# A change to a kernel

A Trainium2 kernel in raw Bass. Each change is traced through the code before it is run; then its result is given, and at the end why.

## The inputs

From the reference program:

~~~python
D_MODEL = 2048
BATCH = 1
SEQ = 256
DEPTH = 1
N_HEADS = 8
HEAD_DIM = 128
ATTN_DIM = N_HEADS * HEAD_DIM
IDX_HEADS = 16
IDX_DIM = 64
TOPK_MAX = 256
Q_BLOCK = 128
NUM_BUCKETS = 32
MAX_DISTANCE = 128
CONV_CH = 1024
CONV_WIDTH = 31
D_FF = 5632
FFN_RES_WEIGHT = 0.5
EPS = 1e-6
IN_SPLITS = (ATTN_DIM,
             ATTN_DIM,
             ATTN_DIM,
             IDX_HEADS * IDX_DIM,
             IDX_DIM,
             IDX_HEADS,
             2 * CONV_CH,
             2 * D_MODEL)
IN_DIM = int(sum(IN_SPLITS))
IN_OFFSETS = tuple(int(o) for o in np.cumsum(IN_SPLITS)[:-1])
kernel_name = "hybrid_dsa_conformer_gated_macaron"
_drawn_inputs = setup_inputs
def setup_inputs(seed: int = 0) -> dict:
    key = jax.random.key(seed)
    ks = iter(jax.random.split(key, 32))
    f32 = jnp.float32
    def w(shape, fan_in):
        return jax.random.normal(next(ks), (DEPTH,) + shape, f32) * fan_in ** -0.5
    def gain(n):
        return 1.0 + 0.05 * jax.random.normal(next(ks), (DEPTH, n), f32)
    def small(n, s=0.02):
        return s * jax.random.normal(next(ks), (DEPTH, n), f32)
    x = jax.random.normal(next(ks), (BATCH, SEQ, D_MODEL), f32)
    rel_bias = 0.5 * jax.random.normal(next(ks), (NUM_BUCKETS, N_HEADS), f32)
    return {
        "x": x,
        "rel_bias": rel_bias,
        "ffn1_pre_g": gain(D_MODEL),
        "ffn1_wg": w((D_MODEL, D_FF), D_MODEL),
        "ffn1_wu": w((D_MODEL, D_FF), D_MODEL),
        "ffn1_wd": w((D_FF, D_MODEL), D_FF),
        "ffn1_post_g": gain(D_MODEL),
        "mix_pre_g": gain(D_MODEL),
        "w_in": w((D_MODEL, IN_DIM), D_MODEL),
        "b_gate": small(2 * D_MODEL, 0.1),
        "w_o": w((ATTN_DIM, D_MODEL), ATTN_DIM),
        "conv_dw": w((CONV_WIDTH, CONV_CH), CONV_WIDTH),
        "conv_dw_b": small(CONV_CH),
        "conv_ln_g": gain(CONV_CH),
        "conv_ln_b": small(CONV_CH),
        "w_pw2": w((CONV_CH, D_MODEL), CONV_CH),
        "w_out": w((D_MODEL, D_MODEL), D_MODEL),
        "mix_post_g": gain(D_MODEL),
        "ffn2_pre_g": gain(D_MODEL),
        "ffn2_wg": w((D_MODEL, D_FF), D_MODEL),
        "ffn2_wu": w((D_MODEL, D_FF), D_MODEL),
        "ffn2_wd": w((D_FF, D_MODEL), D_FF),
        "ffn2_post_g": gain(D_MODEL),
    }
def setup_inputs(seed=0):
    import zlib
    import numpy as np
    out = dict(_drawn_inputs(seed))
    spreads = {}
    factors = {'conv_ln_b': 4.273, 'ffn2_post_g': 3.581}
    for name, (base, spread) in spreads.items():
        noise = np.random.default_rng([zlib.crc32(name.encode()), seed]).standard_normal(out[name].shape)
        drawn = base * np.exp(spread * noise) if base else spread * noise
        out[name] = __import__('jax').numpy.asarray(drawn.astype(out[name].dtype))
    for name, factor in factors.items():
        out[name] = (out[name] * factor).astype(out[name].dtype)
    return out
~~~

## The kernel

This version passes the check below. Parts that the changes do not touch are left out, as marked.

~~~python
import numpy as np
import concourse.bass as bass
from concourse import mybir
from contextlib import ExitStack
P = 128
D = 2048
SEQ = 256
TT = SEQ // P
KT = D // P
FF = 5632
FT = FF // P
CW = 512
EPS = 1e-6
HEADS, HD = 8, 128
IH, IDIM = 16, 64
# ... lines 16 to 21 left out
RING = 4
SK = 2
BLK = D // CW
KB = CW // P
NH = 2 * BLK
# ... lines 27 to 30 left out
TAKEN = -3.0e30
# ... lines 32 to 35 left out
GLU_AT = KI_AT + IDIM + IH
GATE_AT = GLU_AT + 2 * CONV
NSMALL = IDIM + IH
# ... lines 39 to 45 stand in the diff
    plan += [(f"qk{i}", 8, i % 2) for i in range(6)]
    plan += [(f"v{i}", 8, i) for i in range(2)]
    plan += [(f"gc{i}", 8, i % 2) for i in range(BLK)]
    plan += [(f"pw{i}", 4, i % 2) for i in range(BLK)]
# ... lines 50 to 56 stand in the diff
        if buf is not None:
# ... lines 58 to 63 stand in the diff
    f32, f32r = mybir.dt.float32, mybir.dt.float32r
    ALU, ACT, AX = mybir.AluOpType, mybir.ActivationFunctionType, mybir.AxisListType
    ctx = ExitStack()
    with ctx:
        at = [nc.sbuf_base + (-nc.sbuf_base) % 64]
        WORD = 2048
        def sb(name, shape, dt=f32, over=None):
            size = 4 * int(np.prod(shape[1:]))
            size += -size % 32
            off = at[0] if over is None else over
            if over is None:
                at[0] += size
            return nc.alloc_sbuf_tensor_at(name, shape, dt, offset=off), off
        ident, _ = sb("ident", [P, P])
        mean_w, _ = sb("mean_w", [P, P])
        vec, _ = sb("vec", [P, 80])
        fsq, _ = sb("fsq", [P, TT, BLK])
        stat, _ = sb("stat", [P, 56])
        minus_half, _ = sb("minus_half", [P, 1])
        at[0] += -at[0] % WORD
        res, _ = sb("res", [P, TT, D])
        act_hi, o_act = sb("act_hi", [P, NH, TT, 2, P], f32r)
        act_lo, _ = sb("act_lo", [P, NH, TT, 2, P], f32r)
        fout, _ = sb("fout", [P, NH, TT, HW], over=o_act)
        raw, _ = sb("raw", [P, RING, SK * CW])
# ... lines 89 to 105 stand in the diff
        conv_out, o_cout = sb("conv_out", [P, CT, SEQ])
        qi_t, o_qi = sb("qi_t", [P, IH // 2, SEQ])
        ki_t, _ = sb("ki_t", [P, 2, SEQ])
        q_t, o_q = sb("q_t", [P, HEADS, SEQ])
        k_t, _ = sb("k_t", [P, HEADS, SEQ])
        v_n, _ = sb("v_n", [P, TT, HEADS * HD])
        bias, _ = sb("bias", [P, HEADS, SPAN])
# ... lines 113 to 115 left out
        addmask, _ = sb("addmask", [P, SPAN])
        p_t, o_pt = sb("p_t", [P, 2, SPAN])
        rel_rows, _ = sb("rel_rows", [HEADS, RELS])
        assert at[0] <= h_end, at[0]
        squares, _ = sb("squares", [P, CT, SEQ], over=o_cin)
        conv_hi, _ = sb("conv_hi", [P, CT, SEQ], f32r, over=o_cin)
        conv_lo, _ = sb("conv_lo", [P, CT, SEQ], f32r, over=o_cout)
        attn_hi, _ = sb("attn_hi", [P, HEADS, SEQ], f32r, over=o_qi)
        attn_lo, _ = sb("attn_lo", [P, HEADS, SEQ], f32r, over=o_gpost)
        mix_hi, _ = sb("mix_hi", [P, KT, SEQ], f32r, over=o_q)
        mix_lo, _ = sb("mix_lo", [P, KT, SEQ], f32r, over=o_q + KT * SEQ * 4)
        relu_d, _ = sb("relu_d", [P, 2, 2 * SEQ], over=o_sg)
        logit = [sb("logit0", [P, SPAN], over=o_score)[0], sb("logit1", [P, SPAN], over=o_work)[0]]
        ln_rstd, _ = sb("ln_rstd", [P, 1, SEQ], over=o_pt)
        chan, _ = sb("chan", [P, 2, SEQ], over=o_pt + 4 * SEQ)
        ki_pad, _ = sb("ki_pad", [P, TT, 2, P], over=o_pt)
        small_t, _ = sb("small_t", [NSMALL, SEQ], over=o_pt + 4 * TT * 2 * P)
# ... lines 133 to 141 stand in the diff
        def k_tile(operand, kt, t):
            if operand is act_hi or operand is act_lo:
                return operand[:, kt // 2, t, kt % 2, :]
            return operand[:, kt, t * P:(t + 1) * P]
        def sem(name):
# ... lines 147 to 153 stand in the diff
        consts_ready, vec_loaded = sem("consts_ready"), sem("vec_loaded")
# ... lines 155 to 161 stand in the diff
        zeros_ready, mixrows_full = sem("zeros_ready"), sem("mixrows_full")
        tr_psum, tr_evicted = sem("tr_psum"), sem("tr_evicted")
        kiwi_evicted = sem("kiwi_evicted")
        glu_ready = sem("glu_ready")
        bias_out, bias_full = sem("bias_out"), sem("bias_full")
        conv_tap = sem("conv_tap")
        ln_psum, ln_centred, ln_squares, ln_scaled, convf_ready, convhi_ready, convlo_ready = (
            sem("ln_psum"), sem("ln_centred"), sem("ln_squares"), sem("ln_scaled"), sem("convf_ready"),
            sem("convhi_ready"), sem("convlo_ready"))
        ln_var, ln_std = sem("ln_var"), sem("ln_std")
        chan_summed = sem("chan_summed")
        dots_ready, relu_ready, score_added, score_masked, sel_ready, mask_ready = (
            sem("dots_ready"), sem("relu_ready"), sem("score_added"), sem("score_masked"),
            sem("sel_ready"), sem("mask_ready"))
        logit_psum, max_ready, exp_ready, prob_ready, pt_psum, pt_ready, pv_psum, athi_ready, atlo_ready = (
            sem("logit_psum"), sem("max_ready"), sem("exp_ready"), sem("prob_ready"), sem("pt_psum"),
            sem("pt_ready"), sem("pv_psum"), sem("athi_ready"), sem("atlo_ready"))
        bgate_full, gate_ready = [sem("bgate_full0"), sem("bgate_full1")], sem("gate_ready")
        mixed_ready, mixed_psum, mixhi_ready, mixlo_ready = sem("mixed_ready"), sem("mixed_psum"), sem("mixhi_ready"), sem("mixlo_ready")
        ROOT_OF_PHASE = [1, 2 + TT, 3 + 2 * TT]
# ... lines 182 to 187 left out
        PRE = [0, KT, 2 * KT]
        DWB, LNG, LNB = 3 * KT, 3 * KT + CT, 3 * KT + 2 * CT
        NVEC = 3 * KT + 3 * CT
        RSTD, RPOST, TMP, MX, NMX, RSUM, RINV, MAX8 = 0, 2, 4, 8, 12, 16, 20, 32
        ffn_base = [0, MIX_END]
# ... lines 193 to 199 stand in the diff
            return w.rearrange("(k p) n -> p k n", p=P)
        def slot_view(t, slot, kts, width):
            return t[:, slot, 0:kts * width].rearrange("p (k n) -> p k n", n=width)
        block = ctx.enter_context(nc.Block())
        @block.sync
        def _(sp):
            def load(j, src, slabs_done, kts=SK, width=CW, wait=True):
                if wait:
                    sp.wait_ge(lo_ready, slabs_done)
                sp.dma_start(slot_view(raw, j % RING, kts, width), src).then_inc(raw_full[j % RING], 16)
            XT_BEFORE = {0: (0, 1), 1: (1, 2), 2: (2, 3), 3: (3, 5), 4: (5, 7), 5: (7, 8)}
            X_BEFORE = [9, 10, 11, 12]
            def load_xt(a, b):
                for h in range(a, b):
                    sp.dma_start(x_t[:, h], x_tiles[:, h]).then_inc(xt_full[h], 16)
            def load_x(b):
                xv = x.rearrange("(t p) n -> p t n", p=P)
                sp.dma_start(res[:, :, b * CW:(b + 1) * CW], xv[:, :, b * CW:(b + 1) * CW]).then_inc(x_full[b], 16)
            def ffn(f):
                base = ffn_base[f]
                def up(it):
                    for j in range(UP_SLABS):
                        if f == 0 and isinstance(it, int):
                            if j in XT_BEFORE:
                                load_xt(*XT_BEFORE[j])
                            if j in X_BEFORE:
                                load_x(X_BEFORE.index(j))
# ... lines 227 to 235 stand in the diff
                        n = DOWN_SLABS * o + j
                        load(n, rows(w_down[f])[:, j * SK:(j + 1) * SK, o * CW:(o + 1) * CW], down0 + n - RING + 1)
            def chunk(name, w, col, width=CW, kts=SK):
                n0, slabs, _, _ = MIX[name]
# ... lines 240 to 268 left out
        def _(pool):
# ... lines 270 to 304 left out
            def load_bgate(g):
                col = (D if g < BLK else 0) + (g % BLK) * CW
                if g >= 2:
                    _, _, buf, freed = MIX[gates[g - 2]]
# ... lines 309 to 339 left out
        def _(act):
# ... lines 341 to 343 left out
            def hi(j, done, loads, first=False, kts=SK, width=CW):
                act.wait_ge(raw_full[j % RING], 16 * loads)
                if not first:
                    act.wait_ge(mm_done, done)
                elif j == 0:
                    nc.scalar.activation(whi[:, 0, 0:CW], raw[:, 0, 0:CW], ACT.Copy).then_inc(first_tile, 1)
                    nc.scalar.activation(whi[:, 0, CW:SK * CW], raw[:, 0, CW:SK * CW], ACT.Copy).then_inc(hi_ready, 1)
                    return
                nc.scalar.activation(whi[:, j % RING, 0:kts * width], raw[:, j % RING, 0:kts * width],
                                     ACT.Copy).then_inc(hi_ready, 1)
            def act_hi_half(p, h, a=0, b=TT):
# ... lines 355 to 360 left out
                for k in range(2):
                    kt = 2 * h + k
                    src = x_t[:, h, a:b, k, :] if p == 0 else block_tiles(kt % NH, a, b)
                    ins = nc.scalar.activation(act_hi[:, h, a:b, k, :], src, ACT.Copy,
                                               scale=vec[:, PRE[p] + kt:PRE[p] + kt + 1])
# ... lines 366 to 376 left out
            def start_phase(p, hi_at):
                if p == 0:
                    for h in range(2):
                        act_hi_half(p, h)
                        hi_at(h)
                    hi_at(2)
                    act_hi_half(p, 2)
                    hi_at(3)
                else:
                    chunk_squares(*LAST[p - 1], 0)
                    hi_at(0)
                    act_hi_half(p, 0, 0, 1)
                    act_hi_half(p, 1, 0, 1)
                    hi_at(1)
                    chunk_squares(*LAST[p - 1], 1)
                    act_hi_half(p, 2, 0, 1)
                    hi_at(2)
                    hi_at(3)
                    for h in range(TILED):
                        act_hi_half(p, h, 1, 2)
                act_hi_half(p, 3)
                hi_at(4)
                act_hi_half(p, 4)
                hi_at(5)
                act_hi_half(p, 5)
                hi_at(6)
                act_hi_half(p, 6)
                hi_at(7)
                act_hi_half(p, 7)
            def chunk_squares(done, buf, o, t):
                if t == 0 and o == BLK - 1:
# ... lines 408 to 464 stand in the diff
            def span(name, a, b):
                for j in range(a, b):
                    hi_in(name, j)
            def produced(name):
                n0, slabs, buf, _ = MIX[name]
                act.wait_ge(mm_done, n0 + slabs)
                return buf
            def to_nat(name, use):
# ... lines 473 to 476 left out
                ins.then_inc(acc_free[buf], 1)
# ... lines 478 to 491 left out
            def sigmoid_gate(name, t_out):
                _, _, buf, freed = MIX[name]
                act.wait_ge(acc_free[buf], freed + 1)
                nc.scalar.activation(t_out, t_out, ACT.Sigmoid).then_inc(gate_ready, 1)
            def small_out(i):
                act.wait_ge(tr_psum, i + 1)
                for t in range(TT):
                    src = half(i)[:, 0, t * P:t * P + NSMALL]
                    for a in range(2):
                        nc.scalar.activation(ki_pad[:, t, a, IDIM * a:IDIM * (a + 1)], src[:, 0:IDIM], ACT.Copy,
                                             scale=stat[:, RSTD + t:RSTD + t + 1])
# ... lines 503 to 645 left out
        def _(dve):
            steps = [0]
            def link(ins):
                steps[0] += 1
                ins.then_inc(dve_step, 1)
                dve.wait_ge(dve_step, steps[0])
            def lo(j, ready, kts=SK, width=CW):
                dve.wait_ge(hi_ready, ready)
                n = kts * width
                nc.vector.tensor_tensor(wlo[:, j % RING, 0:n], raw[:, j % RING, 0:n], whi[:, j % RING, 0:n],
                                        ALU.subtract).then_inc(lo_ready, 1)
# ... lines 657 to 688 left out
            def act_lo_half(p, h, a=0, b=TT):
                dve.wait_ge(acthi_ready, half_count(p, h, b - 1))
                for k in range(2):
                    kt = 2 * h + k
                    src = x_t[:, h, a:b, k, :] if p == 0 else block_tiles(kt % NH, a, b)
                    ins = nc.vector.scalar_tensor_tensor(out=act_lo[:, h, a:b, k, :], in0=src,
# ... lines 695 to 701 left out
            def start_phase(p, lo_at):
                add = add_half if p else lambda h: None
# ... lines 704 to 746 left out
            def gain_tile(sub, buf, o, t):
                dve.wait_ge(squared, TT * BLK * sub + TT * o + t + 1)
                return nc.vector.tensor_tensor(fout[:, 2 * o:2 * o + 2, t, :], acc[:, buf, t, :].rearrange("p (h n) -> p h n", n=HW),
                                               gpost[:, o * CW:(o + 1) * CW].rearrange("p (h n) -> p h n", n=HW), ALU.mult)
            def times_gain(sub, buf, o):
                for t in range(TT):
                    ins = gain_tile(sub, buf, o, t)
# ... lines 754 to 795 stand in the diff
            def conv(n):
                for s in range(taps[0], min(taps[0] + n, CT * TAPS)):
                    c, w = s // (2 * TAPS) * 2 + s % 2, s % (2 * TAPS) // 2
                    if s % (2 * TAPS) == 0:
                        dve.wait_ge(tr_evicted, 3 if c < KB else 6)
                    src, dst = conv_in[:, c, w:w + SEQ], conv_out[:, c, :]
                    if w == 0:
                        ins = nc.vector.tensor_scalar(dst, src, dwt[:, c, 0:1], vec[:, DWB + c:DWB + c + 1], ALU.mult, ALU.add)
                    else:
                        dve.wait_ge(conv_tap, s - 1)
                        ins = nc.vector.scalar_tensor_tensor(out=dst, in0=src, scalar=dwt[:, c, w:w + 1], in1=dst,
# ... lines 807 to 809 left out
            def produced(name):
                n0, slabs, buf, _ = MIX[name]
# ... lines 812 to 820 left out
            def glu_mult(i):
                for name in f"gt{i}", f"a{i}":
                    _, _, buf, freed = MIX[name]
                    dve.wait_ge(acc_free[buf], freed + 1)
                nc.vector.tensor_tensor(nat[:], nat[:], sg[:], ALU.mult).then_inc(glu_ready, 1)
            def gate_bias(name, g, dst):
                buf = produced(name)
                dve.wait_ge(bgate_full[g % 2], 16 * (g // 2 + 1))
                for t in range(TT):
                    ins = nc.vector.scalar_tensor_tensor(out=dst[:, t, :], in0=acc[:, buf, t, :], scalar=stat[:, RSTD + t:RSTD + t + 1],
                                                         in1=bgate[:, g % 2, :], op0=ALU.mult, op1=ALU.add)
                ins.then_inc(acc_free[buf], 1)
            def add_scores(u):
                t, n, at0 = (1, SEQ, 0) if u % 2 == 0 else (0, P, SEQ)
                dve.wait_ge(relu_ready, u + 1)
                for a, dst in ((0, score), (1, work)):
                    d, h = dst[:, at0:at0 + n], u // 2 * 2 + a
                    src, w = relu_d[:, u % 2, a * n:(a + 1) * n], small[:, t, IDIM + h:IDIM + h + 1]
                    if u < 2:
                        ins = nc.vector.tensor_scalar(d, src, w, None, ALU.mult)
                    else:
                        dve.wait_ge(score_added, 2 * (u - 2) + a + 1)
                        ins = nc.vector.scalar_tensor_tensor(out=d, in0=src, scalar=w, in1=d, op0=ALU.mult, op1=ALU.add)
# ... lines 844 to 846 left out
            def top8(r):
                parts = ((0, 0, SEQ), (1, SEQ, P))
                src = score if r == 0 else work
# ... lines 850 to 1008 left out
        def _(pe):
            def mm(o, a, b, **kw):
                return nc.tensor.matmul(o, a, b, **kw)
# ... lines 1012 to 1021 left out
            def slab(j, ready, buf, hi_, lo_, first, last, kts=SK, width=CW, opening=False):
                vh, vl = slot_view(whi, j % RING, kts, width), slot_view(wlo, j % RING, kts, width)
                for k in range(kts):
                    kt = first + k
                    o = [acc[:, buf, t, 0:width] for t in range(TT)]
                    if opening and k == 0:
                        pe.wait_ge(first_tile, 1)
                    elif k == opening:
                        pe.wait_ge(hi_ready, ready)
                    for t in range(TT):
                        mm(o[t], k_tile(hi_, kt, t), vh[:, k, :], start=kt == 0, stop=False)
                    for t in range(TT):
                        mm(o[t], k_tile(lo_, kt, t), vh[:, k, :], start=False, stop=False)
                    if k == 0:
                        pe.wait_ge(lo_ready, ready)
                    for t in range(TT):
                        ins = mm(o[t], k_tile(hi_, kt, t), vl[:, k, :], start=False, stop=kt == last)
                ins.then_inc(mm_done, 1)
            def last_slabs(p, args_of):
                for j in range(RING):
                    ins = slab_tile(0, *args_of(j))
                ins.then_inc(tile0_done, 1)
                for j in range(RING):
                    slab_tile(1, *args_of(j)).then_inc(mm_done, 1)
# ... lines 1046 to 1055 stand in the diff
                if h >= BLK:
                    pe.wait_ge(actlo_ready, half_count(p, h - BLK))
                elif a:
                    pe.wait_ge(actlo_ready, half_count(p, h, 0))
                transposed(res[:, :, h * HW:(h + 1) * HW], 2 * h % NH, 2, a, b).then_inc(act_psum, 1)
            def start_phase(p, args_of):
                if p == 0:
                    for j in range(TILED):
                        pe.wait_ge(actlo_ready, half_count(p, j))
                        slab(*args_of(j), opening=j == 0)
                else:
                    act_half(p, 2, 0, 1)
                    for j in range(TILED):
                        if j == TILED - 1:
                            act_half(p, 0, 1, 2)
                            act_half(p, 1, 1, 2)
                        pe.wait_ge(actlo_ready, half_count(p, j, 0))
                        slab_tile(0, *args_of(j))
                    act_half(p, 2, 1, 2)
                    for j in range(TILED):
                        pe.wait_ge(actlo_ready, half_count(p, j, 1))
                        slab_tile(1, *args_of(j)).then_inc(mm_done, 1)
                        if j < 2:
                            act_half(p, 3 + j)
                for j in range(TILED, NH):
                    pe.wait_ge(actlo_ready, half_count(p, j))
                    slab(*args_of(j))
                    if p and j < 6:
# ... lines 1084 to 1120 stand in the diff
                if a == 0:
                    pe.wait_ge(acc_free[buf], freed)
                def args_of(j):
                    return j, n0 + j + 1, buf, hi_, lo_, j * kts, count * kts - 1, kts, width
                ahead = RING if name == f"out{BLK - 1}" else 0
# ... lines 1126 to 1129 left out
            def tr(i, emit):
                if i >= 2:
                    pe.wait_ge(tr_evicted, i - 1)
                emit(KB * (i % 2)).then_inc(tr_psum, 1)
# ... lines 1134 to 1307 left out
~~~

## The check

Each version is built for the chip and then run in the instruction-level simulator with its race detector on. The run must end, and the outputs must be finite and agree with the reference within bounds. A version can fail by a data race, a semaphore race, a deadlock, NaN or inf, wrong values, a read of memory that it has not written, or a refusal by the build. The simulator fills memory that was never written with NaN and refuses most reads of bytes that still belong to an earlier tile. The race detector takes semaphore waits and drains, with what follows from them, as order. Queue order serves between TensorE's matmuls and transposes, except in the row-tile case below; on another engine it does not order a compute instruction's write after an earlier compute instruction's read, whatever the distance. It also counts as data races, when nothing orders them, two engines on one PSUM bank and 32-partition quadrant, reads included; two matmuls from different row tiles of one tiling mode into one bank and quadrant; and two Pool instructions in which different Q7 cores both read or both write the same 16 partitions, the cores being counted from each operand's start partition. A wait on an engine's compute instruction covers its earlier compute instructions. Most reads of SBUF or PSUM bytes last written under another tensor's name are refused, padding included.

## Change 1, to the kernel above

~~~diff
--- before.py
+++ after.py
@@ -39,7 +39,7 @@
 UP_CHUNKS = FF // CW
 UP_SLABS = 2 * KT // SK
 DOWN_SLABS = FT // SK
-FFN_LEFT = UP_CHUNKS + BLK // 2
+FFN_LEFT = [2, 3]
 FFN_SLABS = UP_CHUNKS * UP_SLABS + BLK * DOWN_SLABS
 def mix_chunks():
     plan = [("a0", 8, 0), ("gt0", 8, 1), ("kiwi", 4, None), ("a1", 8, 0), ("gt1", 8, 1)]
@@ -50,7 +50,7 @@
     for i in range(BLK):
         plan += [(f"ga{i}", 8, 0), (f"wo{i}", 4, 1)]
     plan += [(f"out{i}", 8, i % 2) for i in range(BLK)]
-    at, freed, table = FFN_SLABS, [FFN_LEFT, FFN_LEFT], {}
+    at, freed, table = FFN_SLABS, list(FFN_LEFT), {}
     for name, slabs, buf in plan:
         table[name] = (at, slabs, buf, None if buf is None else freed[buf])
         at += slabs
@@ -58,6 +58,13 @@
             freed[buf] += 1
     return table, at, freed
 MIX, MIX_END, MIX_FREED = mix_chunks()
+SEVEN = (1, 3, 5)
+SUMMED = UP_CHUNKS - 1
+DOWN_BUF = (2, 1, 0, 1)
+M1, M5, M6, M7 = range(4)
+C11, C21, C12, C22 = range(4)
+S5, S6, S3, S7 = range(4)
+P_SUM, R_SUM, Z_SUM = range(3)
 def build(nc, x, rel_bias, f1_wg, f1_wu, f1_wd, f1_post, w_in, b_gate, w_o, conv_dw,
           w_pw2, w_out, mix_post, f2_wg, f2_wu, f2_wd, f2_post,
           bucket_rows, x_tiles, columns, bias_scratch, out):
@@ -89,17 +96,29 @@
         whi, _ = sb("whi", [P, RING, SK * CW], f32r)
         wlo, _ = sb("wlo", [P, RING, SK * CW], f32r)
         h_hi, o_h = sb("h_hi", [P, FT, SEQ], f32r)
-        h_lo, _ = sb("h_lo", [P, FT, SEQ], f32r)
+        h_lo, o_hlo = sb("h_lo", [P, FT, SEQ], f32r)
         h_end = at[0]
+        h_f, _ = sb("h_f", [P, FT, SEQ], over=o_hlo)
         gpost, o_gpost = sb("gpost", [P, D])
+        nat, o_nat = sb("nat", [P, TT, CW])
         sg, o_sg = sb("sg", [P, TT, CW])
-        nat, _ = sb("nat", [P, TT, CW])
-        junk, _ = sb("junk", [P, D], over=o_sg)
-        bgate, _ = sb("bgate", [P, 2, CW])
+        junk, _ = sb("junk", [P, D], over=o_nat)
+        bgate, o_bgate = sb("bgate", [P, 2, CW])
+        assert o_bgate == o_sg + 4 * TT * CW
+        comb, _ = sb("comb", [P, 4, CW], over=o_sg)
         small, _ = sb("small", [P, TT, NSMALL])
         dwt, _ = sb("dwt", [P, CT, TAPS])
         assert at[0] <= nc.sbuf_usable_end, at[0]
-        x_t, _ = sb("x_t", [P, NH, TT, 2, P], over=o_h)
+        x_t, _ = sb("x_t", [P, NH, TT, 2, P], over=h_end - 4 * KT * SEQ)
+        at[0] = o_h
+        asum_hi, _ = sb("asum_hi", [P, len(SEVEN), 4, P], f32r)
+        asum_lo, _ = sb("asum_lo", [P, len(SEVEN), 4, P], f32r)
+        asum, _ = sb("asum", [P, len(SEVEN), 4, P])
+        afull, _ = sb("afull", [P, len(SEVEN), TT, 2, P])
+        wsum, _ = sb("wsum", [P, 3, CW])
+        wsum_hi, _ = sb("wsum_hi", [P, 3, CW], f32r)
+        wsum_lo, _ = sb("wsum_lo", [P, 3, CW], f32r)
+        assert at[0] <= o_hlo, at[0]
         at[0] = o_h
         conv_in, o_cin = sb("conv_in", [P, CT, PAD + SEQ])
         at[0] += -at[0] % 512
@@ -133,9 +152,12 @@
         dw_rows, _ = sb("dw_rows", [TAPS, CONV], over=o_gconv)
         onehot, _ = sb("onehot", [BUCKETS, RELS + 1], over=o_gconv + 4096)
         relb, _ = sb("relb", [BUCKETS, HEADS], over=o_gconv + 4096 + 4 * (RELS + 1))
-        acc = ctx.enter_context(nc.psum_tensor("acc", [P, 2, TT, CW], f32))
-        msc = ctx.enter_context(nc.psum_tensor("msc", [P, 4, CW], f32))
-        blocks = msc[:].rearrange("p b (c t) -> p (b c) t", t=SEQ)
+        banks = ctx.enter_context(nc.psum_tensor("banks", [P, 8, CW], f32))
+        acc = banks[:].rearrange("p (b t) n -> p b t n", t=TT)
+        msc = banks[:, 4:8, :]
+        blocks = msc.rearrange("p b (c t) -> p (b c) t", t=SEQ)
+        def spare_blocks(group):
+            return banks[:, 4 * group + M6:4 * group + M7 + 1, :].rearrange("p b (c t) -> p (b c) t", t=SEQ)
         kiwi = msc[0:NSMALL, 1, 0:SEQ]
         def block_tiles(block, a, b):
             return blocks[:, block, a * P:b * P].rearrange("p (t n) -> p t n", n=P)
@@ -147,7 +169,7 @@
             return ctx.enter_context(nc.semaphore(name))
         raw_full = [sem(f"raw_full{i}") for i in range(RING)]
         hi_ready, lo_ready, mm_done = sem("hi_ready"), sem("lo_ready"), sem("mm_done")
-        acc_free = [sem("acc_free0"), sem("acc_free1")]
+        acc_free = [sem("acc_free0"), sem("acc_free1"), sem("acc_free2")]
         x_full = [sem(f"x_full{b}") for b in range(BLK)]
         xt_full = [sem(f"xt_full{h}") for h in range(NH)]
         first_tile = sem("first_tile")
@@ -155,7 +177,12 @@
         res_ready, act_psum, acthi_ready, actlo_ready = sem("res_ready"), sem("act_psum"), sem("acthi_ready"), sem("actlo_ready")
         squared, tile0_done = sem("squared"), sem("tile0_done")
         ssq_ready, root_asked, root_ready = sem("ssq_ready"), sem("root_asked"), sem("root_ready")
-        h_psum, hhi_ready, hlo_ready = sem("h_psum"), sem("hhi_ready"), sem("hlo_ready")
+        h_psum, hf_ready, hhi_ready, hlo_ready = sem("h_psum"), sem("hf_ready"), sem("hhi_ready"), sem("hlo_ready")
+        asum_ready, asumhi_ready, asumlo_ready = sem("asum_ready"), sem("asumhi_ready"), sem("asumlo_ready")
+        wsum_ready, wsumhi_ready, wsumlo_ready, wsum_used = (
+            sem("wsum_ready"), sem("wsumhi_ready"), sem("wsumlo_ready"), sem("wsum_used"))
+        outer_copied, combined, silu_ready, hidden_ready = (
+            sem("outer_copied"), sem("combined"), sem("silu_ready"), sem("hidden_ready"))
         gpost_full = sem("gpost_full")
         stored = sem("stored")
         dve_step = sem("dve_step")
@@ -193,7 +220,17 @@
         freed0 = [[0, 0], MIX_FREED]
         LAST = [(FFN_SLABS, 1, BLK - 1), (MIX_END, MIX["out3"][2], BLK - 1), (MIX_END + FFN_SLABS, 1, BLK - 1)]
         LAST_ADDS = [(0, 2), (2, 4), (4, 6), (6, 7), (7, 8)]
-        LEFT = [[FFN_LEFT, FFN_LEFT], MIX_FREED, [n + FFN_LEFT for n in MIX_FREED]]
+        LEFT = [FFN_LEFT, MIX_FREED, [n + m for n, m in zip(MIX_FREED, FFN_LEFT)]]
+        def seven_before(f, c, i=0):
+            return len(SEVEN) * (SUMMED * f + c - 1) + i
+        def combined_count(f, c, n):
+            return 5 * (SUMMED * f + c - 1) + n
+        def summed_chunks(loop, one):
+            one(1, 1)
+            with loop(1, SUMMED // 2) as k:
+                one(2 * k, 0)
+                one(2 * k + 1, 1)
+            one(SUMMED, 0)
         w_up = [(f1_wg, f1_wu), (f2_wg, f2_wu)]
         w_down = [f1_wd, f2_wd]
         def rows(w):
@@ -227,9 +264,12 @@
                         w, k = rows(w_up[f][j // (UP_SLABS // 2)]), (j % (UP_SLABS // 2)) * SK
                         load(j, w[:, k:k + SK, bass.ts(it, CW)], base + UP_SLABS * it + j - RING + 1,
                              wait=not (f == 0 and isinstance(it, int) and j < RING))
+                def summed(c, group):
+                    for j in range(UP_SLABS):
+                        load(j, rows(w_up[f][j % 2])[:, j // 2 * SK:j // 2 * SK + SK, bass.ts(c, CW)],
+                             base + UP_SLABS * c + j - RING + 1)
                 up(0)
-                with sp.Fori(1, UP_CHUNKS) as it:
-                    up(it)
+                summed_chunks(sp.Fori, summed)
                 down0 = base + UP_CHUNKS * UP_SLABS
                 for o in range(BLK):
                     for j in range(DOWN_SLABS):
@@ -408,57 +448,88 @@
                     act.wait_ge(tile0_done, LAST.index((done, buf, o)) + 1)
                 else:
                     act.wait_ge(mm_done, done)
-                nc.scalar.activation(junk[:, (TT * buf + t) * CW:(TT * buf + t + 1) * CW], acc[:, buf, t, :],
+                col = (TT * (buf % 2) + t) * CW
+                nc.scalar.activation(junk[:, col:col + CW], acc[:, buf, t, :],
                                      ACT.Square, accum_out=fsq[:, t, o:o + 1]).then_inc(squared, 1)
             def down_squares(done, buf, o):
                 for t in range(TT):
                     chunk_squares(done, buf, o, t)
             def ffn(f):
                 base, p = ffn_base[f], 2 * f
-                def up(it, peeled):
+                def up0():
                     def hi_at(j):
-                        hi(j, base + UP_SLABS * it + j - RING + 1, base // RING + UP_SLABS // RING * it + j // RING + 1,
-                           first=f == 0 and peeled and j < RING)
-                    if peeled:
-                        start_phase(p, hi_at)
-                    else:
-                        for j in range(8):
-                            hi_at(j)
+                        hi(j, base + j - RING + 1, base // RING + j // RING + 1, first=f == 0 and j < RING)
+                    start_phase(p, hi_at)
                     for j in range(8, 12):
                         hi_at(j)
-                        if j < 10 and peeled and p:
+                        if j < 10 and p:
                             row_squares(p, j - 8)
-                        if j == 8 and not peeled:
-                            hidden_hi(it - 1)
-                    if peeled and p == 0:
+                    if p == 0:
                         for t in range(TT):
                             hi_at(12 + t)
                             row_squares(p, t)
-                    act.wait_ge(mm_done, base + UP_SLABS * it + 8)
-                    if peeled:
-                        act.wait_ge(root_ready, ROOT_OF_PHASE[p])
-                    else:
-                        act.wait_ge(acc_free[1], freed0[f][1] + it)
+                    act.wait_ge(mm_done, base + 8)
+                    act.wait_ge(root_ready, ROOT_OF_PHASE[p])
                     for t in range(TT):
                         ins = nc.scalar.activation(sg[:, t, :], acc[:, 0, t, :], ACT.Silu, scale=stat[:, RSTD + t:RSTD + t + 1])
                     ins.then_inc(acc_free[0], 1)
-                    for j in range(14 if peeled and p == 0 else 12, 16):
+                    for j in range(14 if p == 0 else 12, 16):
                         hi_at(j)
-                def hidden_hi(chunk):
-                    act.wait_ge(h_psum, UP_CHUNKS * f + chunk + 1)
-                    nc.scalar.activation(h_hi[:, bass.ds(KB * chunk, KB), :], blocks[:, 0:KB, :], ACT.Copy).then_inc(hhi_ready, 1)
-                up(0, True)
-                with act.Fori(1, UP_CHUNKS) as it:
-                    up(it, False)
+                        if j == 14:
+                            for i in range(len(SEVEN)):
+                                act.wait_ge(asum_ready, len(SEVEN) * f + i + 1)
+                                nc.scalar.activation(asum_hi[:, i], asum[:, i], ACT.Copy).then_inc(asumhi_ready, 1)
+                def gate_silu(c):
+                    act.wait_ge(combined, combined_count(f, c, 5))
+                    for t in range(TT):
+                        ins = nc.scalar.activation(comb[:, C11 + t, :], comb[:, C11 + t, :], ACT.Silu, scale=stat[:, RSTD + t:RSTD + t + 1])
+                    ins.then_inc(silu_ready, 1)
+                def hidden_copy(c, group):
+                    act.wait_ge(h_psum, UP_CHUNKS * f + c + 1)
+                    nc.scalar.activation(h_f[:, bass.ds(KB * c, KB), :], spare_blocks(group), ACT.Copy).then_inc(hf_ready, 1)
+                def summed(c, group):
+                    first = isinstance(c, int) and c == 1
+                    for q in range(UP_SLABS // 2):
+                        seven = seven_before(f, c, SEVEN.index(q)) if q in SEVEN else None
+                        for j in 2 * q, 2 * q + 1:
+                            if q in SEVEN and j % 2:
+                                act.wait_ge(wsum_ready, 4 * seven + 1)
+                            hi(j, base + UP_SLABS * c + j - RING + 1, base // RING + UP_SLABS // RING * c + j // RING + 1)
+                        if q in SEVEN:
+                            act.wait_ge(wsum_ready, 4 * seven + 4)
+                            if not (first and f == 0 and q == SEVEN[0]):
+                                act.wait_ge(wsum_used, seven)
+                            nc.scalar.activation(wsum_hi[:], wsum[:], ACT.Copy).then_inc(wsumhi_ready, 1)
+                        if q == 1 and not first:
+                            gate_silu(c - 1)
+                        if q == 6:
+                            act.wait_ge(wsum_used, seven_before(f, c, len(SEVEN)))
+                            if first:
+                                act.wait_ge(acc_free[1], freed0[f][1] + 1)
+                            else:
+                                act.wait_ge(hidden_ready, SUMMED * f + c - 1)
+                            nc.scalar.activation(comb[:, C11, :], banks[:, 4 * (1 - group) + M1, :], ACT.Copy)
+                            nc.scalar.activation(comb[:, C22, :], banks[:, 4 * (1 - group) + M5, :],
+                                                 ACT.Copy).then_inc(outer_copied, 1)
+                    hidden_copy(c - 1, 1 - group)
+                up0()
+                summed_chunks(act.Fori, summed)
                 down0 = base + UP_CHUNKS * UP_SLABS
                 for o in range(BLK):
                     for j in range(DOWN_SLABS):
                         n = DOWN_SLABS * o + j
+                        if o == 0 and j % 2 == 0:
+                            c = j // 2
+                            act.wait_ge(hf_ready, UP_CHUNKS * f + c + 1)
+                            nc.scalar.activation(h_hi[:, KB * c:KB * c + KB, :], h_f[:, KB * c:KB * c + KB, :],
+                                                 ACT.Copy).then_inc(hhi_ready, 1)
                         hi(n, down0 + n - RING + 1, (down0 + n) // RING + 1)
-                        if o == 0 and j == 8:
-                            hidden_hi(UP_CHUNKS - 1)
+                        if o == 0 and j == 3:
+                            gate_silu(SUMMED)
+                        if o == 0 and j == 10:
+                            hidden_copy(SUMMED, 1)
                         if o and j == 3:
-                            down_squares(down0 + DOWN_SLABS * o, (o - 1) % 2, o - 1)
+                            down_squares(down0 + DOWN_SLABS * o, DOWN_BUF[o - 1], o - 1)
             def hi_in(name, j, kts=SK, width=CW):
                 n = MIX[name][0] + j
                 hi(j, n - RING + 1, n // RING + 1, kts=kts, width=width)
@@ -754,42 +825,105 @@
                 ins.then_inc(acc_free[buf], 1)
             def ffn(f):
                 base, p = ffn_base[f], 2 * f
-                def hidden(chunk, done):
-                    dve.wait_ge(mm_done, done)
-                    dve.wait_ge(acc_free[0], freed0[f][0] + chunk + 1)
+                def act_sums(i):
+                    h = SEVEN[i]
+                    link(nc.vector.tensor_tensor(afull[:, i], act_hi[:, h], act_lo[:, h], ALU.add))
+                    a11, a12, a21, a22 = (afull[:, i, t, k, :] for t in range(TT) for k in range(2))
+                    link(nc.vector.tensor_tensor(asum[:, i, S5, :], a21, a22, ALU.subtract))
+                    nc.vector.tensor_tensor(asum[:, i, S7, :], a11, a21, ALU.subtract)
+                    link(nc.vector.tensor_tensor(asum[:, i, S6, :], asum[:, i, S5, :], a11, ALU.subtract))
+                    nc.vector.tensor_tensor(asum[:, i, S3, :], asum[:, i, S6, :], a12, ALU.add).then_inc(asum_ready, 1)
+                def act_sums_lo(i):
+                    dve.wait_ge(asumhi_ready, len(SEVEN) * f + i + 1)
+                    nc.vector.tensor_tensor(asum_lo[:, i], asum[:, i], asum_hi[:, i], ALU.subtract).then_inc(asumlo_ready, 1)
+                def hidden_of_first():
+                    dve.wait_ge(mm_done, base + UP_SLABS)
+                    dve.wait_ge(acc_free[0], freed0[f][0] + 1)
                     for t in range(TT):
                         ins = nc.vector.scalar_tensor_tensor(out=nat[:, t, :], in0=acc[:, 1, t, :], scalar=stat[:, RSTD + t:RSTD + t + 1],
                                                              in1=sg[:, t, :], op0=ALU.mult, op1=ALU.mult)
                     ins.then_inc(acc_free[1], 1)
-                def hidden_lo(chunk):
-                    dve.wait_ge(hhi_ready, UP_CHUNKS * f + chunk + 1)
-                    kts = bass.ds(KB * chunk, KB)
-                    nc.vector.tensor_tensor(h_lo[:, kts, :], blocks[:, 0:KB, :], h_hi[:, kts, :], ALU.subtract).then_inc(hlo_ready, 1)
+                def hidden(c):
+                    dve.wait_ge(silu_ready, SUMMED * f + c)
+                    dve.wait_ge(h_psum, UP_CHUNKS * f + c)
+                    for t in range(TT):
+                        ins = nc.vector.scalar_tensor_tensor(out=nat[:, t, :], in0=comb[:, C12 + t, :], scalar=stat[:, RSTD + t:RSTD + t + 1],
+                                                             in1=comb[:, C11 + t, :], op0=ALU.mult, op1=ALU.mult)
+                    ins.then_inc(hidden_ready, 1)
+                def weight_sums(seven, loads, slot):
+                    for s in slot, slot + 1:
+                        dve.wait_ge(raw_full[s], 16 * loads)
+                    b11, b21 = raw[:, slot, 0:CW], raw[:, slot, CW:2 * CW]
+                    b12, b22 = raw[:, slot + 1, 0:CW], raw[:, slot + 1, CW:2 * CW]
+                    nc.vector.tensor_tensor(wsum[:, P_SUM, :], b11, b12, ALU.add).then_inc(wsum_ready, 1)
+                    nc.vector.tensor_tensor(b12, b12, b22, ALU.add).then_inc(wsum_ready, 1)
+                    dve.wait_ge(wsum_ready, 4 * seven + 2)
+                    nc.vector.tensor_tensor(wsum[:, R_SUM, :], b12, b11, ALU.add).then_inc(wsum_ready, 1)
+                    dve.wait_ge(wsum_ready, 4 * seven + 3)
+                    nc.vector.tensor_tensor(wsum[:, Z_SUM, :], wsum[:, R_SUM, :], b21, ALU.add).then_inc(wsum_ready, 1)
+                def weight_sums_lo(seven):
+                    dve.wait_ge(wsumhi_ready, seven + 1)
+                    nc.vector.tensor_tensor(wsum_lo[:], wsum[:], wsum_hi[:], ALU.subtract).then_inc(wsumlo_ready, 1)
+                def combine(c, group):
+                    b = 4 * (1 - group)
+                    dve.wait_ge(outer_copied, SUMMED * f + c)
+                    nc.vector.tensor_tensor(comb[:, C12, :], comb[:, C11, :], banks[:, b + M6, :], ALU.add).then_inc(combined, 1)
+                    dve.wait_ge(combined, combined_count(f, c, 1))
+                    nc.vector.tensor_tensor(comb[:, C21, :], comb[:, C12, :], banks[:, b + M7, :], ALU.add).then_inc(combined, 1)
+                    nc.vector.tensor_tensor(comb[:, C12, :], comb[:, C22, :], comb[:, C12, :], ALU.subtract).then_inc(combined, 1)
+                    dve.wait_ge(combined, combined_count(f, c, 2))
+                    nc.vector.tensor_tensor(comb[:, C22, :], comb[:, C22, :], comb[:, C21, :], ALU.subtract).then_inc(combined, 1)
+                def combine_last(c, group, done):
+                    dve.wait_ge(mm_done, done)
+                    dve.wait_ge(combined, combined_count(f, c, 4))
+                    nc.vector.tensor_tensor(comb[:], comb[:], banks[:, 4 * group:4 * group + 4, :], ALU.add).then_inc(combined, 1)
+                def summed(c, group):
+                    first = isinstance(c, int) and c == 1
+                    n0 = base + UP_SLABS * c
+                    for q in range(UP_SLABS // 2):
+                        seven = seven_before(f, c, SEVEN.index(q)) if q in SEVEN else None
+                        if q in SEVEN:
+                            weight_sums(seven, base // RING + UP_SLABS // RING * c + 2 * q // RING + 1, 2 * q % RING)
+                        if q == SEVEN[0] and not first:
+                            combine_last(c - 1, 1 - group, n0)
+                        for j in 2 * q, 2 * q + 1:
+                            lo(j, n0 + j + 1)
+                        if q in SEVEN:
+                            weight_sums_lo(seven)
+                        if q == SEVEN[0]:
+                            if first:
+                                hidden_of_first()
+                            else:
+                                hidden(c - 1)
+                        if q == 6:
+                            combine(c, group)
                 start_phase(p, lambda j: lo(j, base + j + 1))
                 for j in range(8, 16):
                     lo(j, base + j + 1)
                     if j == (9 if p else 13):
                         row_factor(p)
-                with dve.Fori(1, UP_CHUNKS) as it:
-                    first = base + UP_SLABS * it
-                    for j in range(16):
-                        lo(j, first + j + 1)
-                        if j == 3:
-                            hidden(it - 1, first)
-                        if j == 9:
-                            hidden_lo(it - 1)
+                    if 9 <= j < 9 + len(SEVEN):
+                        act_sums(j - 9)
+                for i in range(len(SEVEN)):
+                    act_sums_lo(i)
+                summed_chunks(dve.Fori, summed)
                 down0 = base + UP_CHUNKS * UP_SLABS
                 dve.wait_ge(gpost_full, 16 if f == 0 else 48)
                 for o in range(BLK):
                     for j in range(DOWN_SLABS):
                         n = DOWN_SLABS * o + j
+                        if o == 0 and j % 2 == 0:
+                            c = j // 2
+                            dve.wait_ge(hhi_ready, UP_CHUNKS * f + c + 1)
+                            nc.vector.tensor_tensor(h_lo[:, KB * c:KB * c + KB, :], h_f[:, KB * c:KB * c + KB, :],
+                                                    h_hi[:, KB * c:KB * c + KB, :], ALU.subtract).then_inc(hlo_ready, 1)
                         lo(n, down0 + n + 1)
-                        if o == 0 and j == 3:
-                            hidden(UP_CHUNKS - 1, down0)
-                        if o == 0 and j == 9:
-                            hidden_lo(UP_CHUNKS - 1)
+                        if o == 0 and j == 2:
+                            combine_last(SUMMED, 0, down0)
+                        if o == 0 and j == 5:
+                            hidden(SUMMED)
                         if o and j == 4:
-                            times_gain(2 * f, (o - 1) % 2, o - 1)
+                            times_gain(2 * f, DOWN_BUF[o - 1], o - 1)
             def lo_in(name, j, kts=SK, width=CW):
                 lo(j, MIX[name][0] + j + 1, kts, width)
             taps = [0]
@@ -1046,10 +1180,10 @@
                     if j == 1 and p < 3:
                         act_half(p, 0, 0, 1)
                         act_half(p, 1, 0, 1)
-            def transposed(src, block0, tiles, a=0, b=TT):
+            def transposed(src, block0, tiles, a=0, b=TT, dst=blocks):
                 for k in range(tiles):
                     for t in range(a, b):
-                        ins = nc.tensor.transpose(blocks[:, block0 + k, t * P:(t + 1) * P], src[:, t, k * P:(k + 1) * P], ident[:])
+                        ins = nc.tensor.transpose(dst[:, block0 + k, t * P:(t + 1) * P], src[:, t, k * P:(k + 1) * P], ident[:])
                 return ins
             def act_half(p, h, a=0, b=TT):
                 pe.wait_ge(res_ready, res_count(p, h, b - 1))
@@ -1084,37 +1218,99 @@
                         act_half(p, j + 2)
             def ffn(f):
                 base, p = ffn_base[f], 2 * f
-                def up(it, peeled):
+                def up0():
                     def args_of(j):
-                        return j, base + UP_SLABS * it + j + 1, j // 8, act_hi, act_lo, (j % 8) * SK, KT - 1
+                        return j, base + j + 1, j // 8, act_hi, act_lo, (j % 8) * SK, KT - 1
                     for m in range(2):
-                        if not (peeled and f == 0):
-                            pe.wait_ge(acc_free[m], freed0[f][m] + it)
-                        if peeled and m == 0:
+                        if f:
+                            pe.wait_ge(acc_free[m], freed0[f][m])
+                        if m == 0:
                             start_phase(p, args_of)
                             continue
-                        for j in range(8 * m, 8 * m + 8):
+                        for j in range(8, 16):
                             slab(*args_of(j))
-                            if j == 4 and not peeled:
-                                hidden_transpose(it - 1)
-                def hidden_transpose(chunk):
-                    pe.wait_ge(acc_free[1], freed0[f][1] + chunk + 1)
-                    transposed(nat[:], 0, KB).then_inc(h_psum, 1)
-                up(0, True)
-                with pe.Fori(1, UP_CHUNKS) as it:
-                    up(it, False)
+                def seven_products(c, group, i):
+                    q, seven, b = SEVEN[i], seven_before(f, c, i), 1 - group
+                    ready = base + UP_SLABS * c + 2 * q + 1
+                    g, u = 2 * q % RING, 2 * q % RING + 1
+                    a11, a12, a22 = ([t[:, q, m, k, :] for t in (act_hi, act_lo)] for m, k in ((0, 0), (0, 1), (1, 1)))
+                    a3, a5, a6, a7 = ([t[:, i, n, :] for t in (asum_hi, asum_lo)] for n in (S3, S5, S6, S7))
+                    b11, b21, b12q, b22 = ([t[:, s, k * CW:(k + 1) * CW] for t in (whi, wlo)]
+                                           for s, k in ((g, 0), (g, 1), (u, 0), (u, 1)))
+                    bp, br, bz = ([t[:, n, :] for t in (wsum_hi, wsum_lo)] for n in (P_SUM, R_SUM, Z_SUM))
+                    m1, m5, m6, m7 = (banks[:, 4 * b + n, :] for n in (M1, M5, M6, M7))
+                    m2, m4, m3 = (banks[:, 4 * group + n, :] for n in (C11, C21, C12))
+                    opens, closes = i == 0, i == len(SEVEN) - 1
+                    def high(o, x, w, opens=False):
+                        mm(o, x[0], w[0], start=opens, stop=False)
+                        mm(o, x[1], w[0], start=False, stop=False)
+                    def low(o, x, w, closes=False):
+                        return mm(o, x[0], w[1], start=False, stop=closes)
+                    pe.wait_ge(hi_ready, ready)
+                    high(m1, a11, b11, opens)
+                    high(m2, a12, b21)
+                    pe.wait_ge(lo_ready, ready)
+                    low(m1, a11, b11, closes)
+                    low(m2, a12, b21).then_inc(mm_done, 1)
+                    pe.wait_ge(hi_ready, ready + 1)
+                    high(m3, a3, b22)
+                    high(m7, a7, b12q, opens)
+                    pe.wait_ge(lo_ready, ready + 1)
+                    low(m3, a3, b22)
+                    low(m7, a7, b12q, closes).then_inc(mm_done, 1)
+                    pe.wait_ge(wsumhi_ready, seven + 1)
+                    high(m5, a5, bp, opens)
+                    high(m6, a6, br, opens)
+                    high(m4, a22, bz)
+                    pe.wait_ge(wsumlo_ready, seven + 1)
+                    low(m5, a5, bp, closes)
+                    low(m6, a6, br, closes)
+                    low(m4, a22, bz).then_inc(wsum_used, 1)
+                def summed(c, group):
+                    first = isinstance(c, int) and c == 1
+                    n0 = base + UP_SLABS * c
+                    if not first:
+                        pe.wait_ge(hf_ready, UP_CHUNKS * f + c - 1)
+                    for q in range(UP_SLABS // 2):
+                        if q in SEVEN:
+                            i = SEVEN.index(q)
+                            if i == 0 and first:
+                                for m in range(2):
+                                    pe.wait_ge(acc_free[m], freed0[f][m] + 1)
+                                pe.wait_ge(asumlo_ready, len(SEVEN) * (f + 1))
+                            elif i == 0:
+                                pe.wait_ge(combined, combined_count(f, c - 1, 5))
+                            seven_products(c, group, i)
+                        else:
+                            for j in 2 * q, 2 * q + 1:
+                                slab(j, n0 + j + 1, 2 * group + j % 2, act_hi, act_lo, SK * q, KT - 1)
+                        if q == 6:
+                            pe.wait_ge(combined, combined_count(f, c, 2))
+                            hidden_transpose(c - 1, 1 - group, first)
+                def hidden_transpose(c, group, first=False):
+                    if first:
+                        pe.wait_ge(acc_free[1], freed0[f][1] + 1)
+                    else:
+                        pe.wait_ge(hidden_ready, SUMMED * f + c)
+                    transposed(nat[:], 0, KB, dst=spare_blocks(group)).then_inc(h_psum, 1)
+                up0()
+                summed_chunks(pe.Fori, summed)
                 down0 = base + UP_CHUNKS * UP_SLABS
                 for o in range(BLK):
-                    pe.wait_ge(acc_free[o % 2], freed0[f][o % 2] + UP_CHUNKS + o // 2)
+                    buf = DOWN_BUF[o]
+                    if o == 1:
+                        pe.wait_ge(combined, combined_count(f, SUMMED, 5))
+                    if o == BLK - 1:
+                        pe.wait_ge(acc_free[buf], freed0[f][buf] + 2)
                     def args_of(j):
                         n = DOWN_SLABS * o + j
-                        return n, down0 + n + 1, o % 2, h_hi, h_lo, j * SK, FT - 1
+                        return n, down0 + n + 1, buf, h_hi, h_lo, j * SK, FT - 1
                     for j in range(DOWN_SLABS - (RING if o == BLK - 1 else 0)):
-                        if o == 0 and j == DOWN_SLABS - KB // SK:
-                            pe.wait_ge(hlo_ready, UP_CHUNKS * (f + 1))
+                        if o == 0 and j % 2 == 0:
+                            pe.wait_ge(hlo_ready, UP_CHUNKS * f + j // 2 + 1)
                         slab(*args_of(j))
-                        if o == 0 and j == 4:
-                            hidden_transpose(UP_CHUNKS - 1)
+                        if o == 0 and j == 7:
+                            hidden_transpose(SUMMED, 1)
                 last_slabs(p + 1, lambda j: args_of(DOWN_SLABS - RING + j))
             def slabs(name, a, b, hi_=act_hi, lo_=act_lo, kts=SK, width=CW):
                 n0, count, buf, freed = MIX[name]
~~~

### Trace

1. Hunks in order.
- Constants: FFN_LEFT becomes [2, 3]; SEVEN, SUMMED = 10, DOWN_BUF = (2, 1, 0, 1) and the bank indices are new.
- SBUF: h_f over h_lo; nat and sg swapped; comb over sg and bgate; x_t moved to the tail of h_lo; asum*, afull and wsum* in the h_hi region.
- PSUM: one `banks` tensor of 8 banks; acc, msc and blocks become views.
- Semaphores: acc_free2, hf_ready, asum*, wsum*, outer_copied, combined, silu_ready, hidden_ready.
- SP: slabs of chunks 1 to 10 alternate gate and up.
- ACT: up0, gate_silu, hidden_copy, summed, and h_hi written during down o = 0.
- DVE: act_sums, weight_sums, combine, combine_last, hidden.
- PE: seven_products, summed, down chunks with DOWN_BUF.

2. Space. The h_hi region is 44*256*4 = 45056 bytes. The new names take 3*6144 for asum_hi/lo/asum, 6144 for afull and 3*6144 for wsum/hi/lo, 43008 in all. The assert against o_hlo holds. comb is 4*2048 = 8192 bytes, equal to sg (4096) plus bgate (4096). x_t is 16384 bytes and ends at h_end, clear of the first 28672 bytes of h_lo, so it does not touch asum.

3. Counts. acc_free0 gets one increment from chunk 0 and one from down buffer 0, which is 2. acc_free1 gets one from chunk 0 and two from down buffer 1, which is 3. That is FFN_LEFT. PE's wait `freed0[f][buf] + 2` at o = 3 with buf 1 means chunk 0 and down o = 1 were released. That closes.

4. Is the seven-product algebra right? Activations give S5 = A21-A22, S7 = A11-A21, S6 = S5-A11, S3 = S6+A12. Weights give P = B11+B12, Q = B12+B22, R = Q+B11, Z = R+B21.
- M1+M2 = A11B11+A12B21.
- M1+M6+M7 = A21B11 - A22R; adding M4 = A22(R+B21) gives A21B11+A22B21.
- M5-M1-M6 = A11Q - (A21-A22)B22; adding M3 = S3B22 gives A11B12+A12B22.
- Subtracting M7 instead gives A21B12+A22B22.
The four results match comb's order C11, C21, C12, C22, so the values are right provided Q is what reaches whi and wlo.

5. Banks. Chunk 1 (group 1) puts plain slabs in acc 2 and 3, banks 4 to 7, and the outer products in banks 0 to 3. Chunk 2 swaps them. PE opens group 1's outer banks only after acc_free of both buffers, or after `combined_count(f, c - 1, 5)`, which follows combine_last's read. PE's transposes go to banks M6 and M7 of the outer group after `combined_count(f, c, 2)`, when both have been read. For c = 10, group 0, the outer banks are 4 to 7, and down buffer 2 (banks 4, 5) follows M1 and M5 being copied. No conflict there.

6. Does anything wait for ever? At q = 1 DVE waits raw_full of slots 2 and 3; those loads need lo_ready for the slabs four earlier, already issued by DVE. ACT's hi of slot 3 needs wsum_ready, issued by DVE before its lo. combine at q = 6 needs outer_copied, for which ACT needs wsum_used of the third seven, and PE has wsumlo_ready for it from DVE's q = 5. No cycle appears.

7. Who orders the in-place weight sum? DVE in weight_sums issues, per seven:
- `wsum[:, P_SUM, :], b11, b12`, increment 4*seven+1;
- `nc.vector.tensor_tensor(b12, b12, b22, ALU.add)`, increment 4*seven+2, writing raw[:, slot+1, 0:512];
- then R_SUM, increment +3, and Z_SUM, increment +4.
ACT in summed does, for odd j, `act.wait_ge(wsum_ready, 4 * seven + 1)` and then hi(j), which reads raw[:, j % RING, 0:1024].
First trip: f = 0, c = 1, q = 1, seven = 3*(0+0)+0 = 0, slot = 2, j = 3. ACT is released at wsum_ready 1, when only P_SUM has completed. It reads raw slot 3, columns 0 to 1023, while DVE's second instruction writes slot 3, columns 0 to 511, completing at value 2.
Middle trip: c = 5, q = 3, seven = 13. ACT waits for 53; the write is increment 54. Last trip of f = 0: c = 10, q = 5, seven = 29, wait 117 against write 118.

8. Could another wait of hi close it? hi waits `raw_full[3]`, a DMA completion before the sum, and `mm_done`, about a slab four earlier. Neither follows from the write. The later `wsum_ready, 4 * seven + 4` stands after the hi calls. Nor does DVE order it from its side: it waits for no hi_ready of this slab before writing. The two engines have no order between a read and a write of the same bytes.

9. Values. If ACT read old B12 bytes, whi would hold hi(B12). DVE's lo then gives wlo = Q - hi(B12), unlike a small remainder, and M7 loses precision. That is a consequence of the same race.

10. Next to it on DVE, P_SUM reads b12 and the following instruction overwrites b12 with no wait between. The check says queue order on DVE does not order a write after an earlier read. The same form stands in combine, where C21's add reads comb C12 and the next instruction writes it. These point the same way.

11. Reuse of wsum: the next seven's P_SUM write follows wsum_hi's read through wsumhi_ready, and DVE's own wsum_lo read through the later lo_ready, SP load and raw_full. wsum_hi waits wsum_used, seven. These close.

12. Weighing. Layout, counts and algebra hold. Slot 3's read by ACT and in-place write by DVE lack an order in every seven, first at chunk 1, q = 1, on any schedule. The forecast is a data race, reported before any comparison of values.

Verdict before the run: it fails with a data race (chance of passing: 3 in 100).

### Result

The version failed with a data race.

~~~text
RaceCondition: Single-core race (core 0)
READ(raw_59) without proper synchronization with prior op WRITE(raw_59) which is DVE instruction #55, but this READ is only synchronized with DVE instructions through #54.
Prior Instruction I-4435 : DVE TensorTensor out=[dt.float32@raw_59_set+3072:[[4096, 128], [1, 512]]] in=[dt.float32@raw_59_set+3072:[[4096, 128], [1, 512]], dt.float32@raw_59_set+3584:[[4096, 128], [1, 512]]] op=AluOpType.add  update:S[wsum_ready]++1
Current Instruction I-1750 : ACT Activation wait:S[mm_done]>=16 out=[dt.float32r@whi_60_set+3072:[[4096, 128], [1, 1024]]] in=[dt.float32@raw_59_set+3072:[[4096, 128], [1, 1024]], 0, 1, 0] func=ActivationFunctionType.Copy  update:S[hi_ready]++1
~~~

## Trying a fix

Step 7 found it: DVE #55 is the sum into `b12` at raw byte 3072; ACT's read into `whi` is covered only through #54, `P_SUM`. ACT must count the second increment. Step 10's overwrites, and `wsum` after `weight_sums_lo`, need waits too.

~~~diff
--- before.py
+++ after.py
@@ -494,5 +494,5 @@
                         for j in 2 * q, 2 * q + 1:
                             if q in SEVEN and j % 2:
-                                act.wait_ge(wsum_ready, 4 * seven + 1)
+                                act.wait_ge(wsum_ready, 4 * seven + 2)
                             hi(j, base + UP_SLABS * c + j - RING + 1, base // RING + UP_SLABS // RING * c + j // RING + 1)
                         if q in SEVEN:
@@ -857,4 +857,5 @@
                     b12, b22 = raw[:, slot + 1, 0:CW], raw[:, slot + 1, CW:2 * CW]
                     nc.vector.tensor_tensor(wsum[:, P_SUM, :], b11, b12, ALU.add).then_inc(wsum_ready, 1)
+                    dve.wait_ge(wsum_ready, 4 * seven + 1)
                     nc.vector.tensor_tensor(b12, b12, b22, ALU.add).then_inc(wsum_ready, 1)
                     dve.wait_ge(wsum_ready, 4 * seven + 2)
@@ -865,4 +866,5 @@
                     dve.wait_ge(wsumhi_ready, seven + 1)
                     nc.vector.tensor_tensor(wsum_lo[:], wsum[:], wsum_hi[:], ALU.subtract).then_inc(wsumlo_ready, 1)
+                    dve.wait_ge(wsumlo_ready, seven + 1)
                 def combine(c, group):
                     b = 4 * (1 - group)
@@ -871,6 +873,7 @@
                     dve.wait_ge(combined, combined_count(f, c, 1))
                     nc.vector.tensor_tensor(comb[:, C21, :], comb[:, C12, :], banks[:, b + M7, :], ALU.add).then_inc(combined, 1)
+                    dve.wait_ge(combined, combined_count(f, c, 2))
                     nc.vector.tensor_tensor(comb[:, C12, :], comb[:, C22, :], comb[:, C12, :], ALU.subtract).then_inc(combined, 1)
-                    dve.wait_ge(combined, combined_count(f, c, 2))
+                    dve.wait_ge(combined, combined_count(f, c, 3))
                     nc.vector.tensor_tensor(comb[:, C22, :], comb[:, C22, :], comb[:, C21, :], ALU.subtract).then_inc(combined, 1)
                 def combine_last(c, group, done):
~~~

At seven 0 ACT now waits for 2, the in-place sum itself, so `whi` takes Q. The added DVE waits name increments that DVE has already issued, so they add no cycle, and no count or byte changes. The remaining risk is a later fault that the early stop hid, above all `comb` over `bgate`, whose loads stand partly in left-out lines. A pass is somewhat more likely than not. Chance of passing: 66 in 100.

The patched version passed the check.

The pass confirms the cause and cures the fault in the simulator; the patched version was not run on a chip. The try's "raw byte 3072" is false: 3072 is an element offset, 3 * 1024, hence byte 12288 of `raw` in each partition. The run does not show that the three new DVE waits and the moved wait for `combined_count(f, c, 2)` were each needed, as none was tested alone. The odd slab's `hi` can no longer overlap the in-place sum; the even slab's still can.

## Why change 1 failed

The deciding rule comes from the message and the stated check: a wait covers an engine's instructions only up to the one whose increment it needs. Before the change, ACT and DVE only read `raw` here, and `lo_ready` held back the reload.

A chip would be exposed too. The Trainium skill's overview calls unsynchronised access to the same memory by parallel engines a real hazard. How large the output error would be was not run.

The trace in hindsight. Step 7 decided it; its counts 1/2, 53/54 and 117/118 recount correctly.

Step 11 is false: "DVE's own wsum_lo read through the later lo_ready, SP load and raw_full". For chunk 1, f = 0, the load of slab 23 waits `lo_ready` >= 20, which lo of slab 19 supplies before wsum_lo is issued. Nothing printed orders that read before the P_SUM write at q = 3. The patched version adds `dve.wait_ge(wsumlo_ready, seven + 1)` after wsum_lo.

Both of step 10's write-after-read pairs are ordered in the patched version, by waits for `4 * seven + 1` and `combined_count(f, c, 2)`. A further wait, for `combined_count(f, c, 3)`, orders the overwrite of C22, which step 10 does not list. The message names none of these pairs. The later pass supports the layout, counts and algebra of steps 2 to 6 in the simulator.

To carry over. When an operand is rewritten in place before another engine reads it, number each increment and check that some wait before the read reaches the rewriting instruction or a later compute instruction or drain of its engine, directly or through another engine. For reuse of a scratch buffer, check that the increment relied on is the last read's own or is ordered after that read.
